# A change to a kernel

A Trainium2 kernel in raw Bass for eight cores. Each change is traced through the code before it is run; then its result is given, and at the end why.

## The inputs

From the reference program:

~~~python
D_MODEL = 2048
BATCH = 2
SEQ = 4096
DEPTH = 1
GLA_HEADS = 4
GLA_DK = D_MODEL // (2 * GLA_HEADS)
GLA_DV = D_MODEL // GLA_HEADS
GLA_RANK = 16
GLA_TAU = 16.0
GLA_CHUNK = 64
FOX_HEADS = 8
FOX_DH = 128
FOX_BLOCK = 128
D_FF = 5632
CONV_W = 3
PLE_DIM = 256
LN_EPS = 1e-5
RMS_EPS = 1e-6
ALPHA = (2 * DEPTH) ** 0.25
BETA = (8 * DEPTH) ** -0.25
GLA_QK = GLA_HEADS * GLA_DK
GLA_V = GLA_HEADS * GLA_DV
FOX_W = FOX_HEADS * FOX_DH
SPLITS = (GLA_QK, GLA_QK, GLA_V, GLA_V, GLA_RANK,
          FOX_W, FOX_W, FOX_W, FOX_HEADS,
          D_MODEL, D_MODEL)
N_IN = sum(SPLITS)
def setup_inputs(seed: int = 0) -> dict:
    key = jax.random.key(seed)
    ks = jax.random.split(key, 24)
    f32 = jnp.float32
    def nrm(k, shape, scale):
        return jax.random.normal(k, shape, f32) * scale
    L = DEPTH
    return {
        "x": nrm(ks[0], (BATCH, SEQ, D_MODEL), 1.0),
        "p": nrm(ks[1], (DEPTH, BATCH, SEQ, PLE_DIM), 1.0),
        "w_in": nrm(ks[2], (L, D_MODEL, N_IN), D_MODEL ** -0.5),
        "w_gla_lr": nrm(ks[3], (L, GLA_RANK, GLA_QK), GLA_RANK ** -0.5),
        "b_gla_lr": nrm(ks[4], (L, GLA_QK), 0.1),
        "gla_norm_g": 1.0 + nrm(ks[5], (L, GLA_DV), 0.02),
        "b_forget": jax.random.uniform(ks[6], (L, FOX_HEADS), f32, 1.0, 5.0),
        "w_branch_gla": nrm(ks[7], (L, GLA_V, D_MODEL), GLA_V ** -0.5),
        "w_branch_fox": nrm(ks[8], (L, FOX_W, D_MODEL), FOX_W ** -0.5),
        "w_out": nrm(ks[9], (L, D_MODEL, D_MODEL), BETA * D_MODEL ** -0.5),
        "ln1_g": 1.0 + nrm(ks[10], (L, D_MODEL), 0.02),
        "ln1_b": nrm(ks[11], (L, D_MODEL), 0.02),
        "w_gate": nrm(ks[12], (L, D_MODEL, D_FF), D_MODEL ** -0.5),
        "w_up": nrm(ks[13], (L, D_MODEL, D_FF), D_MODEL ** -0.5),
        "conv_w": nrm(ks[14], (L, CONV_W, D_FF), CONV_W ** -0.5),
        "conv_b": nrm(ks[15], (L, D_FF), 0.02),
        "w_down": nrm(ks[16], (L, D_FF, D_MODEL), BETA * D_FF ** -0.5),
        "ln2_g": 1.0 + nrm(ks[17], (L, D_MODEL), 0.02),
        "ln2_b": nrm(ks[18], (L, D_MODEL), 0.02),
        "w_ple_gate": nrm(ks[19], (L, D_MODEL, D_MODEL), D_MODEL ** -0.5),
        "w_ple_proj": nrm(ks[20], (L, PLE_DIM, D_MODEL), BETA * PLE_DIM ** -0.5),
    }
~~~

## The kernel

This version passes the check below. Parts that the changes do not touch are left out, as marked.

~~~python
import numpy as np
import concourse.bass as bass
import concourse.mybir as mybir
from concourse.bass_utils import run_bass_kernel_spmd
F32 = mybir.dt.float32
BF16 = mybir.dt.bfloat16
AF = mybir.ActivationFunctionType
ALU = mybir.AluOpType
D = 2048
S_LEN = 4096
NWIN = 4098
NOWN = 1026
HALO = 2
NREAL = 1024
OWN0 = NWIN - NOWN
NPRE = OWN0 // 128
QB = 114
NQ = NOWN // QB
NBLK = NPRE + NQ
# ... lines 20 to 24 left out
SCL = 128.0 ** -0.5
# ... lines 26 to 30 left out
def blk(b):
    return (b * 128, 128) if b < NPRE else (OWN0 + (b - NPRE) * QB, QB)
# ... lines 33 to 45 left out
    def up(self, name, *key, by=1):
        s = self.get(name)
        self.now[name] += by
        self.value[name, key] = self.now[name]
        return s, by
    def on(self, name, *key):
        return self.get(name), self.counted.get((name, key), 1)
# ... lines 53 to 58 left out
class Ring:
    def __init__(self, banks):
        self.banks, self.n, self.freed = banks, 0, {}
    def take(self):
        bank = self.banks[self.n % len(self.banks)]
        self.n += 1
        return bank, self.freed.pop(bank, None)
    def freed_by(self, bank, *signal):
        self.freed[bank] = signal
def emit(nc, F):
    def din(name, shape, dt=F32):
        return nc.dram_tensor(name, list(shape), dt, kind="ExternalInput").ap()
# ... lines 71 to 104 left out
    yT = nc.dram_tensor("yT", [D, NREAL], F32, kind="ExternalOutput").ap()
# ... lines 106 to 112 left out
    def sb(shape, dt, at=None):
        n = 1
        for s_ in shape[1:]:
            n *= s_
        nbytes = n * (2 if dt == BF16 else 4)
        off = (top[0] if at is None else at) + 31
        off = off // 32 * 32
        assert off + nbytes <= NA_BYTES, (off, nbytes)
        top[0] = off + nbytes
        v = arena[0:shape[0], off // 4:(off + nbytes) // 4]
        if dt == BF16:
            v = v.bitcast(BF16)
        if len(shape) == 3:
            v = v.rearrange("p (a b) -> p a b", a=shape[1])
# ... lines 127 to 133 stand in the diff
    trib = sb([128, 128], BF16)
    ones = sb([128, 128], F32)
    reset_own = sb([128, NOWN], F32)
    kmask = sb([128, NBLK], F32)
# ... lines 138 to 144 left out
    ln1g, ln1b, ln2g, ln2b = (sb([128, DC], F32) for _ in range(4))
# ... lines 146 to 149 left out
    ones33 = sb([128, NBLK], F32)
    assert top[0] <= 12288
    C0, C1, CEPS_LN, CEPS_RMS = (cst[:, i:i + 1] for i in range(4))
    OFF_XT = 12288
    OFF_OFT = OFF_XT + 32832
    OFF_OGT = OFF_OFT + 16416
    OFF_LOCAL = OFF_OGT + 32832
    XT = sb([128, DC, NOWN], BF16, at=OFF_XT)
    OFT = sb([128, 8, NOWN], BF16, at=OFF_OFT)
# ... lines 159 to 161 left out
    KT = sb([128, 4, NWIN], BF16, at=OFF_OGT)
    VA = sb([128, NBLK, 4, 130], BF16)
    QT = sb([128, 4, NOWN], BF16)
    LF = sb([128, NBLK, 8], F32)
    CK = sb([128, NBLK, 8], F32)
# ... lines 167 to 177 stand in the diff
    KH = sb([128, NPRE, 1024], BF16, at=OFF_LOCAL)
    XK = [sb([128, NPRE, 256], BF16) for _ in range(2)] + [sb([128, NPRE, 256], BF16, at=OFF_OGT + 12288 * k) for k in range(2)]
    OFF_MT = NA_BYTES - DC * 1024 * 2
    MT = sb([128, DC, 1024], BF16, at=OFF_MT)
    GLRP = [sb([32, 512], BF16, at=OFF_MT), sb([32, 512], BF16)]
    LP = [sb([128, 512], F32) for _ in range(2)]
    KHF = [sb([128, 512], BF16) for _ in range(2)]
    CP = [sb([128, 513], F32) for _ in range(8)]
# ... lines 186 to 219 left out
    SACC = [sb([128, 342], F32) for _ in range(2)]
    QACC = [sb([128, 342], F32) for _ in range(2)]
    SQ1 = [sb([128, 342], F32) for _ in range(2)]
# ... lines 223 to 232 left out
    WP4 = [sb([128, 2816], BF16) for _ in range(4)]
    SACC2 = sb([128, NREAL], F32)
    QACC2 = sb([128, NREAL], F32)
    SQ2 = [sb([128, 512], F32) for _ in range(2)]
# ... lines 237 to 239 left out
    YO = [sb([128, 512], F32) for _ in range(4)]
    SGT = [sb([128, 512], F32) for _ in range(2)]
    WPP = sb([128, DC, 256], BF16, at=OFF_GE)
# ... lines 243 to 260 stand in the diff
    gla_panels, panel_end = [], {}
    for h in range(4):
        for what in ("k", "q", "v0", "v1", "r0", "r1"):
            gla_panels.append((what, h))
# ... lines 265 to 269 left out
    for grp in range(2):
# ... lines 271 to 287 left out
    def pe_program(pe):
        ring = Ring([0, 1, 2, 3, 4])
        acc = Ring([5, 6])
        def project(key, frees, out_cols, free, w, act, kc, ready=lambda dc: None):
            bank, busy = ring.take()
# ... lines 293 to 299 left out
            ring.freed_by(bank, *frees)
        barrier(pe, "pe", 0)
        for hp in range(2):
            for ti, (t0, n) in enumerate(FOX_TILES):
                X = XTF[ti % 2]
                def x_ready(dc):
                    if dc % 4 == 0:
                        pe.wait_ge(*F.on("x_in%d%d" % (ti % 2, dc // 4), hp, ti))
                if ti == 0:
                    pe.wait_ge(*F.on("wk_in", hp))
                for h in range(4):
                    project(("k", hp, ti, h), ("out_k_dve" if h % 2 else "out_k_act", hp, ti, h), 128, n, lambda dc: WPF[0][:, dc, h * 128:h * 128 + 128],
                            lambda dc: X[:, dc, 0:n], DC, x_ready if h == 0 else lambda dc: None)
                if ti == 0:
                    pe.wait_ge(*F.on("wv_in", hp))
                for tb, b in enumerate(tile_blks(t0, n)):
                    r0, rows = blk(b)[0] - t0, blk(b)[1]
                    project(("v", hp, ti, tb), ("out_v_dve" if tb % 2 else "out_v_act", hp, ti, tb), rows, 512, lambda dc: X[:, dc, r0:r0 + rows],
                            lambda dc: WPF[1][:, dc, :], DC)
                if hp == 0:
                    for tb, b in enumerate(tile_blks(t0, n)):
                        r0, rows = blk(b)[0] - t0, blk(b)[1]
                        if ti == 0 and tb == 0:
                            pe.wait_ge(*F.on("wff_in"))
                        project(("ff", hp, ti, tb), ("out_ff", ti, tb), rows, 8, lambda dc: X[:, dc, r0:r0 + rows],
                                lambda dc: WFF[:, dc, :], DC)
                if t0 >= OWN0:
                    if t0 == OWN0:
# ... lines 328 to 331 left out
            if hp == 0:
                LFf = LF.rearrange("p b h -> p (b h)")
                pe.wait_ge(*F.on("lf", NBLK - 1))
                for k, m in enumerate((tri, ones)):
                    bank, busy = ring.take()
# ... lines 337 to 339 left out
                    pe.matmul(ps[bank][:, 0:NBLK * 8], lhsT=m, rhs=LFf, start=True, stop=True).then_inc(*F.up("grp", "cum", k))
                    ring.freed_by(bank, "out_cum", k)
            pe.wait_ge(*F.on("out_k_act", hp, 8, 2))
            pe.wait_ge(*F.on("out_k_dve", hp, 8, 3))
            pe.wait_ge(*F.on("out_v_act", hp, 8, 2))
# ... lines 345 to 391 stand in the diff
        for ai, (a, n) in enumerate(ttiles(NOWN)):
            project(("glr", ai), ("out_glr", ai), 16, n, lambda dc: WG16[:, dc, :], lambda dc: XT[:, dc, a:a + n], DC,
                    (lambda dc: pe.wait_ge(*F.on("xt_in%d" % (dc // 4)))) if ai == 0 else lambda dc: None)
        for h in range(4):
            for kc in range(2):
                col = h * 256 + kc * 128
                for ai, (a, n) in enumerate(ttiles(NOWN)):
                    bank, busy = ring.take()
# ... lines 400 to 406 left out
                    ring.freed_by(bank, "out_z", h, kc, ai)
# ... lines 408 to 415 left out
                for tb in range(NQ):
                    bank, busy = ring.take()
# ... lines 418 to 441 left out
            for tb in range(NQ):
# ... lines 443 to 454 left out
                po, busy = acc.take()
# ... lines 456 to 509 left out
        for grp in range(2):
# ... lines 511 to 542 left out
    def pe_prefix(pe):
        small, big, turned = Ring([0, 1]), Ring([2, 3, 4, 5]), Ring([6, 7])
        pe.wait_ge(*F.on("wg16_in"))
        lag = 3
# ... lines 547 to 590 left out
        ring = Ring(list(range(8)))
# ... lines 592 to 606 left out
    def pe_sums(pe, ring, which, ai, sums, squares, q_by):
        for what, src, by in (("s", sums, "ln_dve"), ("q", squares, q_by)):
# ... lines 609 to 612 left out
            pe.wait_ge(*F.on(by, what + "acc", which, ai, DC - 1))
            n = 342 if which == 1 else 512
            pe.matmul(ps[bank][:, 0:n], lhsT=ones, rhs=src, start=True, stop=True).then_inc(*F.up("grp", "ln", which, what, ai))
            ring.freed_by(bank, "ln_dve", "mu" if what == "s" else "var", which, ai)
    def act_program(act):
        barrier(act, "act", 0)
        for hp in range(2):
            for ti, (t0, n) in enumerate(FOX_TILES):
                for h in (0, 2):
                    act.wait_ge(*F.on("grp", "k", hp, ti, h))
                    act.copy(out=KT[:, h, t0:t0 + n], in_=ps[bank_of["k", hp, ti, h]][:, 0:n]).then_inc(*F.up("out_k_act", hp, ti, h))
                for tb, b in list(enumerate(tile_blks(t0, n)))[::2]:
                    rows = blk(b)[1]
                    act.wait_ge(*F.on("grp", "v", hp, ti, tb))
                    act.copy(out=VA[0:rows, b, :, 0:128],
                             in_=ps[bank_of["v", hp, ti, tb]][0:rows, 0:512].rearrange("p (h d) -> p h d", h=4)).then_inc(
                                 *F.up("out_v_act", hp, ti, tb))
                if hp == 0:
                    for tb, b in enumerate(tile_blks(t0, n)):
                        rows = blk(b)[1]
                        act.wait_ge(*F.on("out_ff", ti, tb))
                        act.wait_ge(*F.on("lf0"))
                        act.activation(out=t8[0:rows], in_=t8[0:rows], func=AF.Exp, scale=-1.0, bias=C0[0:rows]).then_inc(*F.up("t8e", ti, tb))
                        act.wait_ge(*F.on("t8e", ti, tb))
                        act.activation(out=LF[0:rows, b, :], in_=t8[0:rows], func=AF.Ln, scale=1.0, bias=C1[0:rows]).then_inc(*F.up("lf", b))
                if t0 >= OWN0:
                    for h in (0, 2):
# ... lines 640 to 662 stand in the diff
            act.wait_ge(*F.on("grp", "glr", ai))
            if ai == 0:
                act.wait_ge(*F.on("glr0"))
            act.copy(out=GLR[0:16, a:a + n], in_=ps[bank_of["glr", ai]][0:16, 0:n]).then_inc(*F.up("out_glr", ai))
        B3 = Bb.rearrange("p (b t) -> p b t", t=QB)
        for h in range(4):
            for kc in range(2):
                for ai, (a, n) in enumerate(ttiles(NOWN)):
# ... lines 671 to 673 left out
                    act.activation(out=Lb[:, a:a + n], in_=ps[bank_of["z", h, kc, ai]][:, 0:n], func=AF.Exp, scale=-1.0,
                                   bias=nblr[:, h * 2 + kc:h * 2 + kc + 1]).then_inc(*F.up("out_z", h, kc, ai))
                act.wait_ge(*F.on("out_z", h, kc, 2))
                act.activation(out=Lb, in_=Lb, func=AF.Ln, scale=1.0, bias=C1).then_inc(*F.up("lsp", h, kc))
                act.wait_ge(*F.on("dcum", h, kc))
                act.activation(out=Db, in_=Db, func=AF.Exp, scale=1.0 / 16, bias=C0).then_inc(*F.up("dexp", h, kc))
                if kc == 0 and h:
                    act.wait_ge(*F.on("state", h - 1, NQ - 2, 1))
                act.activation(out=EBL[:, kc, 0:NQ], in_=B3[:, :, QB - 1], func=AF.Exp, scale=-1.0 / 16, bias=C0).then_inc(*F.up("ebl", h, kc))
                act.activation(out=EN, in_=Bb, func=AF.Exp, scale=1.0 / 16, bias=C0).then_inc(*F.up("en", h, kc))
                act.activation(out=EP, in_=Bb, func=AF.Exp, scale=-1.0 / 16, bias=C0).then_inc(*F.up("ep", h, kc))
                for tb in range(1, NQ, 2):
                    act.wait_ge(*F.on("grp", "kt", h, kc, tb))
                    act.copy(out=KHt[0:QB, tb, kc * 128:(kc + 1) * 128], in_=ps[bank_of["kt", h, kc, tb]][0:QB, 0:64].bitcast(BF16)).then_inc(
# ... lines 688 to 695 left out
            for vc in range(4):
                for ai, (a, n) in enumerate(ttiles(NOWN)):
                    act.wait_ge(*F.on("grp", "gr", h, vc, ai))
                    act.activation(out=SG[:, vc, a:a + n], in_=ps[bank_of["gr", h, vc, ai]][:, 0:n], func=AF.Silu, scale=1.0,
                                   bias=C0).then_inc(*F.up("out_gr", h, vc, ai))
# ... lines 701 to 704 left out
            for tb in range(NQ):
                act.wait_ge(*F.on("go", h, tb))
                for vc in range(4):
# ... lines 708 to 713 left out
                    act.activation(out=SQ, in_=ps[bank_of["go", h, tb]][:, vc * QB:(vc + 1) * QB], func=AF.Square, scale=1.0,
                                   bias=C0).then_inc(*F.up("gsq", h, tb, vc))
# ... lines 716 to 726 left out
        for dch in range(DC):
            for ai, (a, n) in enumerate(ttiles(NOWN)):
                prev = (dch, ai - 1) if ai else (dch - 1, 2)
# ... lines 730 to 756 left out
        for grp in range(2):
# ... lines 758 to 780 left out
        for k, (dch, ai) in enumerate(ple_order):
# ... lines 782 to 787 left out
            act.activation(out=R2[:, dch, ai * 512:ai * 512 + 512], in_=R2[:, dch, ai * 512:ai * 512 + 512], func=AF.Identity,
                           scale=ln2g[:, dch:dch + 1], bias=ln2b[:, dch:dch + 1]).then_inc(*F.up("ln_act", "x2f", k))
# ... lines 790 to 795 left out
    def act_prefix(act):
        for i in range(len(steps) + 1):
# ... lines 798 to 810 left out
            if i >= 1:
                k = i - 1
                act.wait_ge(*F.on("pre_dve", "pcum", k))
                act.activation(out=LP[k % 2], in_=CP[steps[k][1]][:, 0:512], func=AF.Exp, scale=-1.0 / 16, bias=C0).then_inc(*F.up("pre_act", "pdec", k))
        for xc in range(NXC):
            for k in (1, 3):
                act.wait_ge(*F.on("pre_pe", "pm", xc, k))
                act.copy(out=MT[:, xc * 2 + k // 2, 512:1024], in_=ps[bank_of["m", xc, k]]).then_inc(*F.up("pre_act", "mt_act", xc, k))
    def act_rstd(act, which, ai, RS):
        act.wait_ge(*F.on("ln_dve", "var", which, ai))
        act.activation(out=RS, in_=RS, func=AF.Ln, scale=1.0, bias=CEPS_LN).then_inc(*F.up("ln_act", "lnvar", which, ai))
        act.wait_ge(*F.on("ln_act", "lnvar", which, ai))
        act.activation(out=RS, in_=RS, func=AF.Exp, scale=-0.5, bias=C0).then_inc(*F.up("ln_act", "rstd", which, ai))
    def act_affine1(act, ai, dch):
        a, n = ttiles(NOWN)[ai]
        act.wait_ge(*F.on("ln_dve", "xn", 1, ai, dch))
        act.activation(out=X1b[:, dch, a:a + n], in_=R1[:, dch, a:a + n], func=AF.Identity, scale=ln1g[:, dch:dch + 1],
                       bias=ln1b[:, dch:dch + 1]).then_inc(*F.up("ln_act", "x1", ai, dch))
    def act_affine2(act, ai, dch):
        act.wait_ge(*F.on("ln_dve", "xn", 2, ai, dch))
        act.activation(out=X2b[:, dch, HALO + ai * 512:HALO + ai * 512 + 512], in_=R2[:, dch, ai * 512:ai * 512 + 512], func=AF.Identity,
                       scale=ln2g[:, dch:dch + 1], bias=ln2b[:, dch:dch + 1]).then_inc(*F.up("ln_act", "x2", ai, dch))
    def dve_program(dve):
# ... lines 834 to 836 left out
        for i, v in enumerate((0.0, 1.0, 1e-5, 1e-6)):
            dve.memset(cst[:, i:i + 1], v)
        dve.wait_ge(*F.on("consts_sp"))
# ... lines 840 to 847 stand in the diff
                    dve.wait_ge(*F.on("grp", "k", hp, ti, h))
                    dve.tensor_copy(out=KT[:, h, t0:t0 + n], in_=ps[bank_of["k", hp, ti, h]][:, 0:n]).then_inc(*F.up("out_k_dve", hp, ti, h))
                for tb, b in list(enumerate(tile_blks(t0, n)))[1::2]:
                    rows = blk(b)[1]
                    dve.wait_ge(*F.on("grp", "v", hp, ti, tb))
                    dve.tensor_copy(out=VA[0:rows, b, :, 0:128],
                                    in_=ps[bank_of["v", hp, ti, tb]][0:rows, 0:512].rearrange("p (h d) -> p h d", h=4)).then_inc(
                                        *F.up("out_v_dve", hp, ti, tb))
                if hp == 0:
                    for tb, b in enumerate(tile_blks(t0, n)):
                        rows = blk(b)[1]
# ... lines 859 to 861 left out
                        dve.tensor_tensor(out=t8[0:rows], in0=ps[bank_of["ff", hp, ti, tb]][0:rows, 0:8], in1=bfor[0:rows], op=ALU.add).then_inc(
                            *F.up("out_ff", ti, tb))
                if t0 >= OWN0:
                    for h in (1, 3):
                        dve.wait_ge(*F.on("grp", "q", hp, ti, h))
                        dve.tensor_copy(out=QT[:, h, t0 - OWN0:t0 - OWN0 + n], in_=ps[bank_of["q", hp, ti, h]][:, 0:n]).then_inc(
                            *F.up("out_q_dve", hp, ti, h))
            if hp == 0:
                dve.wait_ge(*F.on("grp", "cum", 1))
                dve.tensor_copy(out=TOT.rearrange("p b h -> p (b h)"), in_=ps[bank_of["cum", 1]][:, 0:NBLK * 8]).then_inc(*F.up("out_cum", 1))
                dve.wait_ge(*F.on("out_cum", 1))
                for h in range(8):
                    m = dve.tensor_tensor_scan(out=INC[:, :, h], data0=ones33, data1=TOT[:, :, h], initial=0.0, op0=ALU.mult, op1=ALU.add)
                m.then_inc(*F.up("inc"))
                dve.wait_ge(*F.on("inc"))
                dve.tensor_tensor(out=CK, in0=INC, in1=TOT, op=ALU.subtract).then_inc(*F.up("ck", 0))
                dve.wait_ge(*F.on("ck", 0))
                dve.tensor_tensor(out=CK.rearrange("p b h -> p (b h)"), in0=CK.rearrange("p b h -> p (b h)"),
                                  in1=ps[bank_of["cum", 0]][:, 0:NBLK * 8], op=ALU.add).then_inc(*F.up("out_cum", 0))
# ... lines 881 to 929 stand in the diff
        B3 = Bb.rearrange("p (b t) -> p b t", t=QB)
        for h in range(4):
            for kc in range(2):
# ... lines 933 to 935 left out
                dve.tensor_tensor_scan(out=Bb, data0=reset_own, data1=Lb, initial=0.0, op0=ALU.mult, op1=ALU.add).then_inc(*F.up("bcum", h, kc))
                dve.wait_ge(*F.on("bcum", h, kc))
                dve.tensor_tensor(out=Db.rearrange("p (b t) -> p b t", t=QB), in0=B3, in1=B3[:, :, QB - 1:QB].broadcast_to([128, NQ, QB]),
                                  op=ALU.subtract).then_inc(*F.up("dcum", h, kc))
                for ai, (a, n) in enumerate(ttiles(NOWN)):
                    dve.wait_ge(*F.on("grp", "gk", h, kc, ai))
                    dve.wait_ge(*F.on("dexp", h, kc))
                    if ai == 0 and h:
                        dve.wait_ge(*F.on("grp", "kt", h - 1, kc, NQ - 1))
                    pk = ps[bank_of["gk", h, kc, ai]]
                    dve.tensor_tensor(out=KHT[:, kc, a:a + n], in0=pk[:, 0:n], in1=Db[:, a:a + n], op=ALU.mult).then_inc(*F.up("khat", h, kc, ai))
                    dve.wait_ge(*F.on("en", h, kc))
                    if ai == 0 and kc == 0 and h:
                        dve.wait_ge(*F.on("go", h - 1, NQ - 1))
                    dve.tensor_tensor(out=KNT[:, kc, a:a + n], in0=pk[:, 0:n], in1=EN[:, a:a + n], op=ALU.mult).then_inc(*F.up("knot", h, kc, ai))
                    dve.wait_ge(*F.on("grp", "gq", h, kc, ai))
                    dve.wait_ge(*F.on("ep", h, kc))
                    dve.scalar_tensor_tensor(out=QPT[:, kc, a:a + n], in0=ps[bank_of["gq", h, kc, ai]][:, 0:n], scalar=256.0 ** -0.5,
                                             in1=EP[:, a:a + n], op0=ALU.mult, op1=ALU.mult).then_inc(*F.up("qhat", h, kc, ai))
                for tb in range(0, NQ, 2):
# ... lines 956 to 969 left out
            for tb in range(NQ):
# ... lines 971 to 977 left out
                po = ps[bank_of["go", h, tb]]
# ... lines 979 to 1045 left out
        for grp in range(2):
# ... lines 1047 to 1076 left out
                    dve.tensor_tensor(out=HB[:, fl, a:a + n], in0=ps[bank_of["up", grp, fl, ai]][:, 0:n], in1=GE[:, a:a + n], op=ALU.mult).then_inc(
                        *F.up("out_up", grp, fl, ai))
# ... lines 1079 to 1121 left out
    def dve_prefix(dve):
# ... lines 1123 to 1126 left out
        for i in range(len(steps) + 4):
            if i < len(steps):
# ... lines 1129 to 1137 left out
                dve.tensor_tensor_scan(out=CP[c][:, 1:513], data0=C1.broadcast_to([128, 512]), data1=LP[i % 2], initial=CP[c][:, 0:1],
                                       op0=ALU.mult, op1=ALU.add).then_inc(*F.up("pre_dve", "pcum", i))
            if 1 <= i <= len(steps):
# ... lines 1141 to 1145 left out
                dve.tensor_tensor(out=KHF[k % 2], in0=ps[bank_of["pk", k]], in1=LP[k % 2], op=ALU.mult).then_inc(*F.up("pre_dve", "khf", k))
# ... lines 1147 to 1149 left out
                dve.wait_ge(*F.on("pre_pe", "pt", k))
                dve.tensor_copy(out=KH[:, t * 4:t * 4 + 4, c * 128:c * 128 + 128],
                                in_=ps[bank_of["pt", k]][:, 0:256].bitcast(BF16).rearrange("p (b f) -> p b f", b=4)).then_inc(*F.up("pre_dve", "kh", k))
        for xc in range(NXC):
# ... lines 1154 to 1159 stand in the diff
            dve.wait_ge(*F.on("ln_dve", "xn", which, ai - 1, DC - 1))
        dve.tensor_scalar(out=MU[:, 0:n], in0=ps[bank_of["ln", which, "s", ai]][:, 0:n], scalar1=1.0 / D, scalar2=None, op0=ALU.mult).then_inc(
            *F.up("ln_dve", "mu", which, ai))
        dve.wait_ge(*F.on("ln_dve", "mu", which, ai))
        dve.tensor_tensor(out=RS[:, 0:n], in0=MU[:, 0:n], in1=MU[:, 0:n], op=ALU.mult).then_inc(*F.up("ln_dve", "mu2", which, ai))
        dve.wait_ge(*F.on("ln_dve", "mu2", which, ai))
        dve.wait_ge(*F.on("grp", "ln", which, "q", ai))
        dve.scalar_tensor_tensor(out=RS[:, 0:n], in0=ps[bank_of["ln", which, "q", ai]][:, 0:n], scalar=1.0 / D, in1=RS[:, 0:n],
                                 op0=ALU.mult, op1=ALU.subtract).then_inc(*F.up("ln_dve", "var", which, ai))
        dve.wait_ge(*F.on("ln_act", "rstd", which, ai))
    def dve_apply(dve, which, ai, dch, r, MU, RS):
        n = 342 if which == 1 else 512
        dve.wait_ge(*F.on("ln_act", "sq", which, ai, dch))
        dve.tensor_tensor(out=r, in0=r, in1=MU[:, 0:n], op=ALU.subtract).then_inc(*F.up("ln_dve", "xd", which, ai, dch))
        dve.wait_ge(*F.on("ln_dve", "xd", which, ai, dch))
        dve.tensor_tensor(out=r, in0=r, in1=RS[:, 0:n], op=ALU.mult).then_inc(*F.up("ln_dve", "xn", which, ai, dch))
    def pool_program(pool):
        pool.dma_start(out=ident[:], in_=ident_d).then_inc(*F.up("consts_pool", 0, by=16))
        pool.dma_start(out=trib[:], in_=tri_d).then_inc(*F.up("consts_pool", 1, by=16))
# ... lines 1179 to 1183 left out
        for hp in range(2):
# ... lines 1185 to 1283 left out
    for program, engine in for_engines:
# ... lines 1285 to 1292 left out
def kernel(x, p, w_in, w_gla_lr, b_gla_lr, gla_norm_g, b_forget, w_branch_gla, w_branch_fox, w_out,
# ... lines 1294 to 1334 left out
    for c in range(8):
# ... lines 1336 to 1343 left out
        for i in range(NBLK):
            t0, n = blk(i)
# ... lines 1346 to 1348 left out
        back = xw[:OWN0][::-1]
# ... lines 1350 to 1363 left out
~~~

## The check

Each version is built for the chip and then run in the instruction-level simulator with its race detector on. The run must end, and the outputs must be finite and agree with the reference within bounds. A version can fail by a data race, a semaphore race, a deadlock, NaN or inf, wrong values, a read of memory that it has not written, or a refusal by the build. The simulator fills memory that was never written with NaN and refuses most reads of bytes that still belong to an earlier tile.

## Change 1, to the kernel above

~~~diff
--- before.py
+++ after.py
@@ -127,7 +127,9 @@
         elif len(shape) == 4:
             v = v.rearrange("p (a b c) -> p a b c", a=shape[1], b=shape[2])
         return v
-    ps = [nc.alloc_psum_tensor("ps%d" % i, [128, 512], F32)[:, :] for i in range(8)]
+    psum = nc.alloc_psum_tensor("psum", [128, 8 * 512], F32)[:, :]
+    ps = [psum[:, 512 * i:512 * i + 512] for i in range(8)]
+    pairs = [psum[:, 1024 * i:1024 * i + 1024].rearrange("p (a n) -> p a n", a=2) for i in range(2)]
     bank_of = {}
     ident = sb([128, 128], BF16)
     tri = sb([128, 128], F32)
@@ -167,11 +169,15 @@
     TOT = sb([128, NBLK, 8], F32)
     INC = sb([128, NBLK, 8], F32)
     WFF = sb([128, DC, 8], BF16)
-    BI = [sb([128, NBLK], F32) for _ in range(2)]
-    PT4 = [sb([128, 512], BF16) for _ in range(3)]
-    TMP = [sb([128, 512], F32) for _ in range(2)]
-    ON = [sb([128, 128], BF16) for _ in range(2)]
-    sm = sb([128, 8], F32)
+    EB = TOT[:, 0:NPRE, :]
+    FQ = sb([128, NQ, 8], F32)
+    BI = [sb([128, NQ, NQ], F32) for _ in range(2)]
+    PP = [sb([128, 2, 342], BF16) for _ in range(3)]
+    PO = [sb([128, 1026], BF16) for _ in range(2)]
+    TMP = [sb([128, 1026], F32) for _ in range(2)]
+    OP = sb([128, 3, 130], F32)
+    RD = sb([128, 4], F32)
+    ON = [sb([128, 3, 128], BF16) for _ in range(2)]
     t8 = sb([128, 8], F32)
     WPF = [sb([128, DC, 512], BF16) for _ in range(3)]
     WGK = sb([128, DC, 1024], BF16, at=OFF_OGT)
@@ -243,18 +249,28 @@
     X2b = X1b
     items = []
     for h in range(4):
-        for i in range(NQ):
-            qb = NPRE + i
-            js = list(range(0, qb + 1, 4))
-            for gi, j0 in enumerate(js):
-                items.append((h, i, qb, j0, min(4, qb + 1 - j0), gi == 0, gi == len(js) - 1))
+        for t in range(3):
+            own = [("own", h, t, 3 * g) for g in range(t + 1)]
+            pre = [("pre", h, t, 2 * g) for g in range(NPRE // 2)]
+            items += pre[:4] + own + pre[4:]
     n_it = len(items)
+    nth, first_it, last_it = [], {}, {}
+    for it, (kind, h, t, b) in enumerate(items):
+        nth.append(sum(1 for x in items[:it] if x[0] == kind))
+        first_it.setdefault((kind, h, t), it)
+        last_it[kind, h, t] = it
+    pre_its = [it for it in range(n_it) if items[it][0] == "pre"]
+    own_its = [it for it in range(n_it) if items[it][0] == "own"]
+    n_pre, n_own = len(pre_its), len(own_its)
+    tail = {last_it["pre", h, t]: (h, t) for h in range(4) for t in range(3)}
+    def own_cols(t, j):
+        if j < 3 * t:
+            return (j % 3) * 342, 0
+        return (0, 342, 570)[j - 3 * t], j - 3 * t
     x_used = {}
     for hp in range(2):
         for ti, (t0, n) in enumerate(FOX_TILES):
             x_used[hp, ti] = ("q", hp, ti, 3) if t0 >= OWN0 else ("v" if hp else "ff", hp, ti, len(tile_blks(t0, n)) - 1)
-    ends = [(hp, kk) for hp in range(2) for kk in range(n_it) if items[kk][6]]
-    on_before = {e: ends[i - 2] if i >= 2 else None for i, e in enumerate(ends)}
     steps = [(t, c) for t in range(NRT) for c in range(8)]
     gla_heads = [(h, kc) for h in range(4) for kc in range(2)]
     before = dict(zip(gla_heads[1:], gla_heads))
@@ -345,47 +361,70 @@
             pe.wait_ge(*F.on("out_v_dve", hp, 8, 1))
             pe.wait_ge(*F.on("out_q_act", hp, 8, 2))
             pe.wait_ge(*F.on("out_q_dve", hp, 8, 3))
-            if hp == 0:
-                pe.wait_ge(*F.on("va1"))
+            slots = Ring([0, 1])
             for kk in range(n_it + 2):
                 if kk < n_it:
-                    h, i, qb, j0, nj, first, last = items[kk]
-                    bank, busy = ring.take()
-                    bank_of["s", hp, kk] = bank
-                    if busy:
-                        pe.wait_ge(*F.on(*busy))
-                    for jj in range(nj):
-                        t0, rows = blk(j0 + jj)
-                        m = pe.matmul(ps[bank][0:rows, jj * QB:(jj + 1) * QB], lhsT=KT[:, h, t0:t0 + rows],
-                                      rhs=QT[:, h, i * QB:(i + 1) * QB], start=True, stop=True)
-                    m.then_inc(*F.up("grp", "s", hp, kk))
-                    ring.freed_by(bank, "out_s", hp, kk)
+                    kind, h, t, b = items[kk]
+                    if kind == "pre":
+                        slot, busy = slots.take()
+                        bank_of["s", hp, kk] = slot
+                        if busy:
+                            pe.wait_ge(*F.on(*busy))
+                        for k in range(2):
+                            m = pe.matmul(pairs[slot][:, k, 0:342], lhsT=KT[:, h, (b + k) * 128:(b + k + 1) * 128],
+                                          rhs=QT[:, h, t * 342:t * 342 + 342], start=True, stop=True)
+                        m.then_inc(*F.up("grp", "s", hp, kk))
+                        slots.freed_by(slot, "att_act", "pre", hp, kk)
+                    else:
+                        for j in range(b, b + 3):
+                            slot, busy = slots.take()
+                            bank_of["so", hp, kk, j] = slot
+                            if busy:
+                                pe.wait_ge(*F.on(*busy))
+                            q0 = t * 342 + own_cols(t, j)[1] * QB
+                            pe.matmul(pairs[slot][0:QB, 0, 0:t * 342 + 342 - q0], lhsT=KT[:, h, OWN0 + j * QB:OWN0 + (j + 1) * QB],
+                                      rhs=QT[:, h, q0:t * 342 + 342], start=True, stop=True).then_inc(*F.up("grp", "so", hp, kk, j))
+                            slots.freed_by(slot, "att_dve", "biased", hp, kk, j)
                 if kk >= 2:
                     it = kk - 2
-                    h, i, qb, j0, nj, first, last = items[it]
-                    if first:
-                        pa, busy = acc.take()
+                    kind, h, t, b = items[it]
+                    acc = ps[4 + 2 * ((h * 3 + t) % 2) + (kind == "own")]
+                    first, last = it == first_it[kind, h, t], it == last_it[kind, h, t]
+                    if first and it == first_it["pre", h, t] and (hp, h * 3 + t) >= (0, 2):
+                        n2 = hp * 12 + h * 3 + t - 2
+                        pe.wait_ge(*F.on("att_dve", "mixed", n2 // 12, n2 % 12))
+                    if kind == "pre":
+                        if t == 0 and b == 0:
+                            pe.wait_ge(*F.on("att_dve", "vs", hp, h))
+                        pe.wait_ge(*F.on("att_act", "pre", hp, it))
+                        for k in range(2):
+                            for i in range(3):
+                                m = pe.matmul(acc[0:QB, i * 130:i * 130 + 130], lhsT=PP[nth[it] % 3][:, k, i * QB:(i + 1) * QB], rhs=VA[:, b + k, h, :],
+                                              start=(first and k == 0 and i == 0), stop=(last and k == 1), skip_group_check=True)
+                    else:
+                        pe.wait_ge(*F.on("att_act", "own", hp, it))
+                        if last:
+                            pe.wait_ge(*F.on("att_dve", "masked", hp, it))
+                        for j in range(b, b + 3):
+                            c0, i0 = own_cols(t, j)
+                            for i in range(i0, 3):
+                                c = c0 + (i - i0) * QB
+                                m = pe.matmul(acc[0:QB, i * 130:i * 130 + 130], lhsT=PO[nth[it] % 2][0:QB, c:c + QB], rhs=VA[0:QB, NPRE + j, h, :],
+                                              start=(first and j == b and i == 0), stop=(j == 3 * t + i), skip_group_check=True)
+                    m.then_inc(*F.up("pv", hp, it))
+                for back, lag in ((6, 0), (2, 1)):
+                    it = kk - back
+                    if it in tail and (it < n_it - 1) == (lag == 0):
+                        h, t = tail[it]
+                        slot, busy = slots.take()
+                        bank_of["ot", hp, h, t] = slot
                         if busy:
                             pe.wait_ge(*F.on(*busy))
-                    bank_of["po", hp, it] = pa
-                    if last:
-                        pe.wait_ge(*F.on("masked", hp, it))
-                    else:
-                        pe.wait_ge(*F.on("exp", hp, it))
-                    for jj in range(nj):
-                        rows = blk(j0 + jj)[1]
-                        m = pe.matmul(ps[pa][0:QB, 0:130], lhsT=PT4[it % 3][0:rows, jj * QB:(jj + 1) * QB], rhs=VA[0:rows, j0 + jj, h, :],
-                                      start=(first and jj == 0), stop=(last and jj == nj - 1))
-                    m.then_inc(*F.up("pv", hp, it))
-                    if last:
-                        acc.freed_by(pa, "on", hp, it)
-                        bank, busy = ring.take()
-                        bank_of["ot", hp, it] = bank
-                        if busy:
-                            pe.wait_ge(*F.on(*busy))
-                        pe.wait_ge(*F.on("on", hp, it))
-                        pe.transpose(ps[bank][:, 0:QB // 2].bitcast(BF16), ON[(h * NQ + i) % 2][0:QB, :], ident[0:QB, 0:QB]).then_inc(*F.up("grp", "ot", hp, it))
-                        ring.freed_by(bank, "out_ot" + ("_act" if i % 2 else "_dve"), hp, it)
+                        pe.wait_ge(*F.on("att_dve", "on", hp, h * 3 + t))
+                        for i in range(3):
+                            m = pe.transpose(pairs[slot][:, 0, i * 57:i * 57 + 57].bitcast(BF16), ON[(h * 3 + t) % 2][0:QB, i, :], ident[0:QB, 0:QB])
+                        m.then_inc(*F.up("grp", "ot", hp, h, t))
+                        slots.freed_by(slot, "att_dve", "oft", hp, h * 3 + t)
         barrier(pe, "pe", 1)
         pe_prefix(pe)
         ring, acc = Ring([0, 1, 2, 3, 4]), Ring([5, 6])
@@ -640,23 +679,28 @@
                         act.wait_ge(*F.on("grp", "q", hp, ti, h))
                         act.copy(out=QT[:, h, t0 - OWN0:t0 - OWN0 + n], in_=ps[bank_of["q", hp, ti, h]][:, 0:n]).then_inc(
                             *F.up("out_q_act", hp, ti, h))
-            for kk in range(n_it + 1):
-                if kk < n_it:
-                    h, i, qb, j0, nj, first, last = items[kk]
-                    rows = blk(j0)[1]
-                    act.wait_ge(*F.on("out_s", hp, kk))
-                    if kk >= 3:
-                        act.wait_ge(*F.on("pv", hp, kk - 3))
-                    elif hp == 1:
-                        act.wait_ge(*F.on("pv", 0, n_it - 1))
-                    act.activation(out=PT4[kk % 3][0:rows, 0:nj * QB], in_=TMP[kk % 2][0:rows, 0:nj * QB], func=AF.Exp, scale=1.0, bias=C0[0:rows]).then_inc(
-                        *F.up("exp", hp, kk))
-                if kk >= 1:
-                    h, i, qb, j0, nj, first, last = items[kk - 1]
-                    if last and i % 2:
-                        act.wait_ge(*F.on("grp", "ot", hp, kk - 1))
-                        act.copy(out=OFT[:, hp * 4 + h, i * QB:(i + 1) * QB],
-                                 in_=ps[bank_of["ot", hp, kk - 1]][:, 0:QB // 2].bitcast(BF16)).then_inc(*F.up("out_ot_act", hp, kk - 1))
+            if hp == 0:
+                act.wait_ge(*F.on("att_dve", "eb"))
+                act.activation(out=EB.rearrange("p b h -> p (b h)"), in_=EB.rearrange("p b h -> p (b h)"), func=AF.Exp, scale=1.0, bias=C0).then_inc(
+                    *F.up("att_act", "eb"))
+                act.activation(out=FQ.rearrange("p b h -> p (b h)"), in_=FQ.rearrange("p b h -> p (b h)"), func=AF.Exp, scale=1.0, bias=C0).then_inc(
+                    *F.up("att_act", "fq"))
+            for kk, (kind, h, t, b) in enumerate(items):
+                if kind == "pre":
+                    act.wait_ge(*F.on("grp", "s", hp, kk))
+                    n3 = hp * n_pre + nth[kk] - 3
+                    if n3 >= 0:
+                        act.wait_ge(*F.on("pv", n3 // n_pre, pre_its[n3 % n_pre]))
+                    act.activation(out=PP[nth[kk] % 3], in_=pairs[bank_of["s", hp, kk]][:, :, 0:342], func=AF.Exp, scale=SCL, bias=C0).then_inc(
+                        *F.up("att_act", "pre", hp, kk))
+                else:
+                    n = 1026 if b < 3 * t else 684
+                    act.wait_ge(*F.on("att_dve", "biased", hp, kk, b + 2))
+                    n2 = hp * n_own + nth[kk] - 2
+                    if n2 >= 0:
+                        act.wait_ge(*F.on("pv", n2 // n_own, own_its[n2 % n_own]))
+                    act.activation(out=PO[nth[kk] % 2][0:QB, 0:n], in_=TMP[nth[kk] % 2][0:QB, 0:n], func=AF.Exp, scale=1.0, bias=C0[0:QB]).then_inc(
+                        *F.up("att_act", "own", hp, kk))
         barrier(act, "act", 1)
         act_prefix(act)
         for ai, (a, n) in enumerate(ttiles(NOWN)):
@@ -840,8 +884,7 @@
         dve.tensor_scalar(out=nblr[:], in0=nblr[:], scalar1=-1.0, scalar2=None, op0=ALU.mult)
         barrier(dve, "dve", 0)
         dve.memset(LF, 0.0).then_inc(*F.up("lf0"))
-        dve.memset(VA[:, :, :, 128:130], 1.0).then_inc(*F.up("va1"))
-        nbi = 0
+        dve.memset(VA[:, :, :, 128:130], 1.0).then_inc(*F.up("va1", 0))
         for hp in range(2):
             for ti, (t0, n) in enumerate(FOX_TILES):
                 for h in (1, 3):
@@ -881,49 +924,71 @@
                 dve.wait_ge(*F.on("out_cum", 0))
                 dve.tensor_tensor(out=CK, in0=CK, in1=kmask.unsqueeze(2).broadcast_to([128, NBLK, 8]), op=ALU.add).then_inc(*F.up("ck", 1))
                 dve.wait_ge(*F.on("ck", 1))
-            for kk in range(n_it + 1):
-                if kk < n_it:
-                    h, i, qb, j0, nj, first, last = items[kk]
-                    hg = hp * 4 + h
-                    w_, rows = nj * QB, blk(j0)[1]
-                    if first:
-                        bi = nbi % 2
-                        nbi += 1
-                        dve.tensor_scalar(out=BI[bi], in0=CK[:, :, hg], scalar1=INC[:, qb, hg:hg + 1], scalar2=None,
-                                          op0=ALU.subtract).then_inc(*F.up("bi", hp, kk))
-                        dve.wait_ge(*F.on("bi", hp, kk))
-                    dve.wait_ge(*F.on("grp", "s", hp, kk))
-                    if kk >= 2:
-                        dve.wait_ge(*F.on("exp", hp, kk - 2))
-                    elif hp:
-                        dve.wait_ge(*F.on("exp", 0, n_it - 1))
-                    dve.scalar_tensor_tensor(out=TMP[kk % 2][0:rows, 0:w_].rearrange("p (j t) -> p j t", j=nj),
-                                             in0=ps[bank_of["s", hp, kk]][0:rows, 0:w_].rearrange("p (j t) -> p j t", j=nj), scalar=SCL,
-                                             in1=BI[bi][0:rows, j0:j0 + nj].unsqueeze(2).broadcast_to([rows, nj, QB]),
-                                             op0=ALU.mult, op1=ALU.add).then_inc(*F.up("out_s", hp, kk))
-                    if last:
-                        dve.wait_ge(*F.on("exp", hp, kk))
-                        dve.tensor_tensor(out=PT4[kk % 3][0:QB, w_ - QB:w_], in0=PT4[kk % 3][0:QB, w_ - QB:w_], in1=trib[0:QB, 0:QB], op=ALU.mult).then_inc(
-                            *F.up("masked", hp, kk))
-                if kk >= 1:
-                    h, i, qb, j0, nj, first, last = items[kk - 1]
-                    if last:
-                        it = kk - 1
-                        po = ps[bank_of["po", hp, it]]
-                        q = (h * NQ + i) % 2
-                        dve.wait_ge(*F.on("pv", hp, it))
-                        dve.tensor_scalar(out=sm[0:QB, 0:1], in0=po[0:QB, 128:129], scalar1=1e-30, scalar2=None, op0=ALU.max).then_inc(*F.up("sm0", hp, it))
-                        dve.wait_ge(*F.on("sm0", hp, it))
-                        dve.reciprocal(out=sm[0:QB, 1:2], in_=sm[0:QB, 0:1]).then_inc(*F.up("sm1", hp, it))
-                        dve.wait_ge(*F.on("sm1", hp, it))
-                        prev = on_before[hp, it]
-                        if prev:
-                            dve.wait_ge(*F.on("grp", "ot", *prev))
-                        dve.tensor_scalar(out=ON[q][0:QB, :], in0=po[0:QB, 0:128], scalar1=sm[0:QB, 1:2], scalar2=None, op0=ALU.mult).then_inc(*F.up("on", hp, it))
-                        if not i % 2:
-                            dve.wait_ge(*F.on("grp", "ot", hp, it))
-                            dve.tensor_copy(out=OFT[:, hp * 4 + h, i * QB:(i + 1) * QB],
-                                            in_=ps[bank_of["ot", hp, it]][:, 0:QB // 2].bitcast(BF16)).then_inc(*F.up("out_ot_dve", hp, it))
+            if hp == 0:
+                dve.tensor_tensor(out=EB, in0=CK[:, 0:NPRE, :], in1=INC[:, NPRE - 1:NPRE, :].broadcast_to([128, NPRE, 8]), op=ALU.subtract)
+                dve.tensor_tensor(out=FQ, in0=INC[:, NPRE - 1:NPRE, :].broadcast_to([128, NQ, 8]), in1=INC[:, NPRE:NBLK, :], op=ALU.subtract).then_inc(
+                    *F.up("att_dve", "eb"))
+                dve.wait_ge(*F.on("att_act", "fq"))
+            for h in range(4):
+                v = VA[:, 0:NPRE, h, :]
+                dve.tensor_tensor(out=v, in0=v, in1=EB[:, :, hp * 4 + h:hp * 4 + h + 1].broadcast_to([128, NPRE, 130]), op=ALU.mult).then_inc(
+                    *F.up("att_dve", "vs", hp, h))
+                if h == 0:
+                    dve_own_bias(dve, hp, 0)
+            for kk in range(n_it + 2):
+                if kk < n_it and items[kk][0] == "own":
+                    kind, h, t, b = items[kk]
+                    if t == 0 and h:
+                        dve_own_bias(dve, hp, h)
+                    n2 = hp * n_own + nth[kk] - 2
+                    if n2 >= 0:
+                        dve.wait_ge(*F.on("att_act", "own", n2 // n_own, own_its[n2 % n_own]))
+                    dve.wait_ge(*F.on("att_dve", "bi", hp, h))
+                    for j in range(b, b + 3):
+                        c0, i0 = own_cols(t, j)
+                        ni = 3 - i0
+                        dve.wait_ge(*F.on("grp", "so", hp, kk, j))
+                        dve.scalar_tensor_tensor(out=TMP[nth[kk] % 2][0:QB, c0:c0 + ni * QB].rearrange("p (i t) -> p i t", i=ni),
+                                                 in0=pairs[bank_of["so", hp, kk, j]][0:QB, 0, 0:ni * QB].rearrange("p (i t) -> p i t", i=ni), scalar=SCL,
+                                                 in1=BI[h % 2][0:QB, j, 3 * t + i0:3 * t + 3].unsqueeze(2).broadcast_to([QB, ni, QB]),
+                                                 op0=ALU.mult, op1=ALU.add).then_inc(*F.up("att_dve", "biased", hp, kk, j))
+                    if b == 3 * t:
+                        dve.wait_ge(*F.on("att_act", "own", hp, kk))
+                        p = PO[nth[kk] % 2]
+                        for c in (0, 342, 570):
+                            dve.tensor_tensor(out=p[0:QB, c:c + QB], in0=p[0:QB, c:c + QB], in1=trib[0:QB, 0:QB], op=ALU.mult).then_inc(
+                                *F.up("att_dve", "masked", hp, kk))
+                if kk - 1 in tail:
+                    h, t = tail[kk - 1]
+                    n = h * 3 + t
+                    acc = 4 + 2 * (n % 2)
+                    dve.wait_ge(*F.on("pv", hp, kk - 1))
+                    dve.tensor_copy(out=OP[0:QB], in_=ps[acc][0:QB, 0:390].rearrange("p (i d) -> p i d", i=3)).then_inc(*F.up("att_dve", "op", hp, n))
+                    dve.wait_ge(*F.on("att_dve", "op", hp, n))
+                    for i in range(3):
+                        dve.scalar_tensor_tensor(out=OP[0:QB, i, :], in0=OP[0:QB, i, :], scalar=FQ[0:QB, 3 * t + i, hp * 4 + h:hp * 4 + h + 1],
+                                                 in1=ps[acc + 1][0:QB, i * 130:i * 130 + 130], op0=ALU.mult, op1=ALU.add).then_inc(
+                                                     *F.up("att_dve", "mixed", hp, n))
+                    dve.wait_ge(*F.on("att_dve", "mixed", hp, n))
+                    dve.tensor_scalar(out=RD[0:QB, 0:3], in0=OP[0:QB, :, 128], scalar1=1e-30, scalar2=None, op0=ALU.max).then_inc(*F.up("att_dve", "sum", hp, n))
+                    dve.wait_ge(*F.on("att_dve", "sum", hp, n))
+                    dve.reciprocal(out=RD[0:QB, 0:3], in_=RD[0:QB, 0:3]).then_inc(*F.up("att_dve", "rec", hp, n))
+                    dve.wait_ge(*F.on("att_dve", "rec", hp, n))
+                    n2 = hp * 12 + n - 2
+                    if n2 >= 0:
+                        dve.wait_ge(*F.on("grp", "ot", n2 // 12, n2 % 12 // 3, n2 % 3))
+                    for i in range(3):
+                        dve.tensor_scalar(out=ON[n % 2][0:QB, i, :], in0=OP[0:QB, i, 0:128], scalar1=RD[0:QB, i:i + 1], scalar2=None, op0=ALU.mult).then_inc(
+                            *F.up("att_dve", "on", hp, n))
+                for it in (kk - 7, kk - 2):
+                    if it in tail and (it < n_it - 1) == (it == kk - 7):
+                        h, t = tail[it]
+                        dve.wait_ge(*F.on("grp", "ot", hp, h, t))
+                        dve.tensor_copy(out=OFT[:, hp * 4 + h, t * 342:t * 342 + 342],
+                                        in_=pairs[bank_of["ot", hp, h, t]][:, 0, 0:171].bitcast(BF16)).then_inc(*F.up("att_dve", "oft", hp, h * 3 + t))
+            if hp == 0:
+                dve.wait_ge(*F.on("pv", 0, n_it - 1))
+                dve.memset(VA[:, :, :, 128:130], 1.0).then_inc(*F.up("va1", 1))
         barrier(dve, "dve", 1)
         dve.memset(GLR, 0.0).then_inc(*F.up("glr0"))
         dve_prefix(dve)
@@ -1154,6 +1219,14 @@
             for k in (0, 2):
                 dve.wait_ge(*F.on("pre_pe", "pm", xc, k))
                 dve.tensor_copy(out=MT[:, xc * 2 + k // 2, 0:512], in_=ps[bank_of["m", xc, k]]).then_inc(*F.up("pre_dve", "mt_dve", xc, k))
+    def dve_own_bias(dve, hp, h):
+        hg = hp * 4 + h
+        if h >= 2:
+            dve.wait_ge(*F.on("att_dve", "biased", hp, last_it["own", h - 2, 2], 8))
+        elif hp:
+            dve.wait_ge(*F.on("att_dve", "biased", 0, last_it["own", h + 2, 2], 8))
+        dve.tensor_tensor(out=BI[h % 2], in0=CK[:, NPRE:NBLK, hg:hg + 1].broadcast_to([128, NQ, NQ]),
+                          in1=INC[:, NPRE:NBLK, hg].unsqueeze(1).broadcast_to([128, NQ, NQ]), op=ALU.subtract).then_inc(*F.up("att_dve", "bi", hp, h))
     def dve_stats(dve, which, ai, n, MU, RS):
         dve.wait_ge(*F.on("grp", "ln", which, "s", ai))
         if ai:
~~~

### Trace

1. The hunks in order.
 - PSUM: eight allocations become one `[128, 4096]` fp32 tensor. `ps[i]` is bank i, and `pairs[0]`, `pairs[1]` are banks 0-1 and 2-3.
 - SBUF: `BI`, `PT4`, `TMP`, `ON`, `sm` are replaced by `EB` (an alias of `TOT`), `FQ`, `BI`, `PP`, `PO`, `TMP`, `OP`, `RD`, `ON`.
 - Items become prefix pairs and own groups; `tail`, `own_cols` are new.
 - PE: `slots = Ring([0, 1])` and accumulators in banks 4-7; the `va1` wait and the attention use of the old ring go.
 - ACT: exponentials of `EB`, `FQ`, `PP`, `PO`.
 - DVE: `va1` gets keys; scaling of `VA`, own bias, mixing, and the `OFT` copies.
 - `dve_own_bias` is added.

2. Space. From `OFF_OGT` = 61536: KT ends at 94320, VA at 128656, QT at 136880. LF, CK, TOT, INC (1056 each from 136896) end at 141120, and WFF at 141376. FQ ends at 141664, BI at 142340, PP at 146488, PO at 150628, TMP at 158888, OP at 160472, RD at 160496, ON at 162048, t8 at 162080, WPF at 211232. `NA_BYTES` is in a left-out line. Against the 208 KiB (212992) that the Trainium skill's SBUF page calls usable, 1760 bytes stay free. Nothing printed shows a refusal.

3. Operand shapes. `pairs[slot][:, :, 0:342]` is read by ACT as two runs, one per bank. Each matmul writes 342 columns at most into one bank. Three 130-column accumulators take 390 of 512 columns. `start` is set only for i == 0 of the first matmul, so the other columns find cleared bits and overwrite, which is the idiom in the Trainium skill's PSUM page. Each mixing DVE operation has one PSUM input. Legal.

4. `EB`: is it written before it is read? DVE computes it from `CK` and `INC` after `ck` 1. The `eb` increment sits on the following `FQ` instruction, ACT waits for it, and DVE waits for `fq`. `TOT` was last read by the first `CK` subtraction, which `ck` 0 has closed. ACT's copies into the `VA` prefix rows at hp = 0 come before `fq` on ACT's queue, and DVE's come before the `out_cum` 1 that DVE waits for. The removed `va1` wait is covered because PE waits for `vs`, behind the memset. The second memset waits for `pv` of the last item. Closed.

5. Which banks hold live data when attention begins? The projection ring is `[0, 1, 2, 3, 4]`. At hp = 0 the six prefix tiles take 4 k + 4 v + 4 ff = 12 banks each, 72 in all. The three own tiles take 4 + 3 + 3 + 4 = 14 each, 42 in all. That is 114 takes, so `cum` 0 gets 114 % 5 = bank 4 and `cum` 1 gets 115 % 5 = bank 0. The tile counts fit the waits on `out_v_act` (8, 2) and `out_q_dve` (8, 3).

6. Who reads bank 0 then? DVE, after `dve.wait_ge(*F.on("grp", "cum", 1))`, runs `dve.tensor_copy(out=TOT..., in_=ps[bank_of["cum", 1]][:, 0:NBLK * 8])`, which increments `out_cum` 1. The release is recorded by `ring.freed_by(bank, "out_cum", k)` in the old ring.

7. What does PE wait for before its first score? `out_k_act`, `out_k_dve`, `out_v_act`, `out_v_dve`, `out_q_act`, `out_q_dve`, all of tile 8. Each DVE increment among these stands before the `TOT` copy in DVE's program. Then `slots` is fresh, so at kk = 0 `slots.take()` returns slot 0 with `busy` None. The item is `("pre", 0, 0, 0)`, and its first matmul writes `pairs[0][:, 0, 0:342]`: bank 0, columns 0 to 341. DVE reads columns 0 to 263 of that bank. No wait on `out_cum` 1 stands between.

8. Does another wait close it indirectly? The `lf` wait precedes the `cum` matmuls. The first wait tied to `CK` is PE's `vs` wait at kk = 2, which comes after the scores of kk = 0 and 1. The old code took the score bank from `ring` and so waited on its `busy`. The write and the read are therefore unordered: a data race and a PE-write/DVE-read collision on one bank. The `cum` matmul's own increment releases DVE just as PE moves on, so they meet in time too. Bank 4 (`cum` 0) is safe: its first accumulator write follows `vs`.

9. The return to the ring at hp = 1. Slot takes per hp are 144 pre + 72 own + 12 turns = 228, so the last turn (index 227) uses slot 1, bank 2. DVE copies it to `OFT`. PE's hp = 1 projection takes 116, bank 1, then 117, bank 2, whose `freed` entry is the old `out_q_act`. No printed wait orders that write behind the `oft` copy: a second race of the same form.

10. Can slots and the lagged transposes lock? Take the tail `it` of (h, t = 1). The next tile has pre items at it+1..it+4 and own items at it+5, it+6, it+7, as t = 2 has three groups. PE emits the turn at kk = it+6, after that own item's three takes. At kk = it+7 own blocks 6, 7, 8 are taken: block 6 uses the other slot, and block 7 uses the turn's slot and waits for `oft` of (h, 1). DVE at kk = it+7 handles own first, waiting for `so` of block 7, and only afterwards reaches `for it in (kk - 7, kk - 2)`, where `oft` is produced. PE waits for DVE and DVE for PE: a cycle at h = 0, t = 2, in hp 0.

11. Other places. `mixed` guards accumulator reuse two tiles back. `BI` reuse waits on `biased` block 8 of h - 2. `PP` and `PO` reuse wait on `pv` three and two back. The `masked` and `own` waits stand before the last own matmuls. These close.

12. Ranking. The bank-0 race of steps 5 to 8 lies at the first score matmul of hp 0, on every schedule. The lock of step 10 is also certain but is met only in the third query tile of head 0, after the run has passed the race. With the race detector on, the unordered bank access should be reported first; a hang is the alternative if the detector misses that pair.

Verdict before the run: it fails with a data race (chance of passing: 2 in 100).

### Result

The version failed with a data race.

~~~text
PsumBankConflict: PSUM bank conflict (core 0): DVE READ(psum) and the earlier PE WRITE(psum) both use PSUM bank 0, partitions 0-31, and nothing orders them: the earlier instruction is PE instruction #1827 and engine DVE is only synchronized with PE instructions through #1826.
Prior Instruction I-2032 :  PE Matmult out=[dt.float32@psum_set:[[4096, 128], [1, 342]]] in=[dt.bfloat16@arena_set+64336:[[106368, 128], [1, 342]], dt.bfloat16@arena_set+30768:[[106368, 128], [1, 128]]] start_tensor_calc=True stop_tensor_calc=True tile_size=(128, 128) tile_position=(0, 0) 
Current Instruction I-27725 : DVE TensorCopy out=[dt.float32@arena_set+34752:[[53184, 128], [1, 264]]] in=[dt.float32@psum_set:[[4096, 128], [1, 264]]]  update:S[out_cum]++1
~~~

## Trying a fix

Steps 5 to 8 found it: PE instruction #1827 is the first score write (342 columns), and the DVE read of 264 columns is the `TOT` copy, which increments `out_cum`. PE needs that wait. Steps 9 and 10 name the two further faults mended here.

~~~diff
--- before.py
+++ after.py
@@ -362,4 +362,6 @@
             pe.wait_ge(*F.on("out_q_act", hp, 8, 2))
             pe.wait_ge(*F.on("out_q_dve", hp, 8, 3))
+            if hp == 0:
+                pe.wait_ge(*F.on("out_cum", 1))
             slots = Ring([0, 1])
             for kk in range(n_it + 2):
@@ -426,4 +428,5 @@
                         m.then_inc(*F.up("grp", "ot", hp, h, t))
                         slots.freed_by(slot, "att_dve", "oft", hp, h * 3 + t)
+            pe.wait_ge(*F.on("att_dve", "oft", hp, 11))
         barrier(pe, "pe", 1)
         pe_prefix(pe)
@@ -981,6 +984,6 @@
                         dve.tensor_scalar(out=ON[n % 2][0:QB, i, :], in0=OP[0:QB, i, 0:128], scalar1=RD[0:QB, i:i + 1], scalar2=None, op0=ALU.mult).then_inc(
                             *F.up("att_dve", "on", hp, n))
-                for it in (kk - 7, kk - 2):
-                    if it in tail and (it < n_it - 1) == (it == kk - 7):
+                for it in (kk - 6, kk - 2):
+                    if it in tail and (it < n_it - 1) == (it == kk - 6):
                         h, t = tail[it]
                         dve.wait_ge(*F.on("grp", "ot", hp, h, t))
~~~

PE now waits for the `TOT` copy before bank 0 and for turn 11's copy before the next projection. Copying at `kk - 6` frees the slot before block 7 needs it; PE's turn at `it + 6` depends only on DVE work already issued, so no new cycle appears. No space is added. Barriers and loads in left-out lines, and values never reached in the first run, remain the risk. Chance of passing: 80 in 100.

The patched version passed the check.

The passing run confirms the bank-0 cure, and it ran to its end with outputs within bounds; the patched version was not run on a chip. The bank-2 wait and the `kk - 6` copy were not tested alone. The patch cures the fault. It gives up the overlap of the first scores with the `TOT` copy and of the hp 1 projection with the last `OFT` copy of hp 0. The second `oft` wait, at hp 1, stands directly before `barrier(pe, "pe", 1)`.

## Why change 1 failed

The Trainium skill's PSUM page gives the rule: a TensorE write and a VectorE access in one bank and quadrant must be ordered. On a chip, an overlap in time of the two accesses raises `PSUM_COLLISION` and gives wrong data, and the scores may overwrite the totals before DVE reads them. Before the change the score bank came from `ring`, whose recorded release made PE wait for each bank's last reader.

The trace in hindsight. Steps 5 to 8 decided it, with the right bank and pair.

Step 2 subtracts correctly from the 208 KiB it names. The arena itself is smaller: the message's arena row is 53184 words = 212736 bytes, so 1504 bytes of it stay free above 211232.

Step 8, "The first wait tied to `CK` is PE's `vs` wait", is false: at kk = 2 the slot 0 `busy` wait on `att_act` `pre` comes first, and ACT stands behind `eb`, computed from `CK`. It still comes after the scores of kk = 0 and 1, so the race stands.

The first run settles the bank-0 race only. The bank-2 race of step 9 and the cycle of step 10 recount correctly (228 takes; block 7 needs `oft`), but no run showed either. The patched version has neither: PE waits for the last `oft` of hp 0 before it projects again, and DVE copies at `kk - 6`, one item earlier, before block 7 can need the slot. Step 9 rests partly on left-out lines, those of `project` among them.

To carry over. When a change replaces a bank ring with a fresh one over the same PSUM banks, list the last readers the old ring recorded for each bank and find a wait for each before the first new write, in both directions.
